# A change to a kernel

A Trainium2 kernel in Tile for eight cores. Each change is traced through the code before it is run; then its result is given, and at the end why.

## The inputs

From the reference program:

~~~python
D_MODEL = 1024
BATCH = 1
SEQ = 256
DEPTH = 1
D_MIX = D_MODEL
MOBA_HEADS = 8
MOBA_HEAD_DIM = 64
MOBA_WIDTH = MOBA_HEADS * MOBA_HEAD_DIM
MOBA_BLOCK = 256
MOBA_TOPK = 3
MOBA_QCHUNK = 128
ROPE_THETA = 500000.0
ROPE_DIM = MOBA_HEAD_DIM // 4
DN_HEADS = 4
DN_KEY_DIM = 128
DN_VAL_DIM = 128
DN_QK_WIDTH = DN_HEADS * DN_KEY_DIM
DN_WIDTH = DN_HEADS * DN_VAL_DIM
DN_CONV = 4
DN_CONV_CH = 2 * DN_QK_WIDTH + DN_WIDTH
DN_CHUNK = 64
IN_SPLITS = (MOBA_WIDTH, MOBA_WIDTH, MOBA_WIDTH, MOBA_WIDTH,
             DN_QK_WIDTH, DN_QK_WIDTH, DN_WIDTH, DN_WIDTH, DN_HEADS, DN_HEADS)
D_IN = sum(IN_SPLITS)
NORM_EPS = 1e-6
NEG_INF = -1e30
kernel_name = "hymba_moba_gated_deltanet_layer"
_drawn_inputs = setup_float32
def setup_float32(seed: int = 0) -> dict:
    key = jax.random.key(0)
    ks = jax.random.split(key, 12)
    f32 = jnp.float32
    nrm = lambda k_, shape: jax.random.normal(k_, shape, f32)
    x = nrm(ks[0], (BATCH, SEQ, D_MODEL))
    c = nrm(ks[1], (BATCH, D_MODEL))
    ada_w = nrm(ks[2], (DEPTH, D_MODEL, 3 * D_MODEL)) * (0.5 * D_MODEL ** -0.5)
    ada_b = 0.01 * nrm(ks[3], (DEPTH, 3 * D_MODEL))
    pre_norm_w = 1.0 + 0.02 * nrm(ks[4], (DEPTH, D_MODEL))
    post_norm_w = 1.0 + 0.02 * nrm(ks[5], (DEPTH, D_MODEL))
    w_in = nrm(ks[6], (DEPTH, D_MODEL, D_IN)) * D_MODEL ** -0.5
    conv_w = nrm(ks[7], (DEPTH, DN_CONV, DN_CONV_CH)) * DN_CONV ** -0.5
    a_log = jnp.log(jax.random.uniform(ks[8], (DEPTH, DN_HEADS), f32, 1.0, 16.0))
    dt = jnp.exp(jax.random.uniform(ks[9], (DEPTH, DN_HEADS), f32, math.log(0.001), math.log(0.1)))
    dt_bias = dt + jnp.log(-jnp.expm1(-dt))
    dn_norm_w = 1.0 + 0.02 * nrm(ks[10], (DEPTH, DN_VAL_DIM))
    w_out = nrm(ks[11], (DEPTH, D_MIX, D_MODEL)) * D_MIX ** -0.5
    return {"x": x, "c": c, "ada_w": ada_w, "ada_b": ada_b, "pre_norm_w": pre_norm_w,
            "post_norm_w": post_norm_w, "w_in": w_in, "conv_w": conv_w, "a_log": a_log,
            "dt_bias": dt_bias, "dn_norm_w": dn_norm_w, "w_out": w_out}
def setup_float32(seed=0):
    import zlib
    import numpy as np
    out = dict(_drawn_inputs(seed))
    spreads = {}
    factors = {'ada_b': 4.716, 'pre_norm_w': 6.122, 'post_norm_w': 22.603, 'dn_norm_w': 27.97}
    for name, (base, spread) in spreads.items():
        noise = np.random.default_rng([zlib.crc32(name.encode()), seed]).standard_normal(out[name].shape)
        drawn = base * np.exp(spread * noise) if base else spread * noise
        out[name] = __import__('jax').numpy.asarray(drawn.astype(out[name].dtype))
    for name, factor in factors.items():
        out[name] = (out[name] * factor).astype(out[name].dtype)
    return out
def setup_inputs():
    return {k: jnp.asarray(v).astype(jnp.bfloat16) for k, v in setup_float32(0).items()}
~~~

## The kernel

This version passes the check below. Lines that stand in the diff are not repeated here, as marked.

~~~python
import numpy as np
import ml_dtypes
import concourse.bass as bass
from concourse import mybir
BF = mybir.dt.bfloat16
F32 = mybir.dt.float32
ACT = mybir.ActivationFunctionType
OP = mybir.AluOpType
AX = mybir.AxisListType
GROUPS = [list(range(8))]
NEG = -1e30
def input_shard_spec():
    eight = ("core_a", "core_b", "hbm")
    return {"c": (None, eight), "ada_w": (None, eight, None)}
def _consts():
    i = np.arange(128)
    r, c = i[:, None], i[None, :]
    ident = np.eye(128)
    upper = (r <= c).astype(np.float64)
    ones = np.ones((128, 128))
    same = (r // 16) == (c // 16)
    bd = same.astype(np.float64)
    m_u = np.where(r <= c, 0.0, NEG)
    m_s = np.where(r > c, 0.0, -NEG)
    m_in = (same & (r > c)).astype(np.float64)
    m_int = (same & (r < c)).astype(np.float64)
    m_off = (~same & (r > c)).astype(np.float64)
    m_caus = np.where(r >= c, 0.0, NEG)
    i16 = ((i[:, None] % 16) == np.arange(16)[None, :]).astype(np.float64)
    perm = np.zeros((128, 128))
    for base in (0, 64):
        for a in range(8):
            perm[base + a + 8, base + a] = 1.0
            perm[base + a, base + a + 8] = 1.0
    blk = ((r % 32) == (c % 32)).astype(np.float64)
    t = np.arange(256, dtype=np.float64)
    inv = np.power(500000.0, -np.arange(0, 16, 2, dtype=np.float64) / 16.0)
    ang = t[None, :] * inv[:, None]
    cos = np.ones((128, 256))
    sin = np.zeros((128, 256))
    for base in (0, 64):
        cos[base : base + 8] = np.cos(ang)
        cos[base + 8 : base + 16] = np.cos(ang)
        sin[base : base + 8] = -np.sin(ang)
        sin[base + 8 : base + 16] = np.sin(ang)
    a = np.concatenate([upper, upper, ones, ones, m_u, m_s, m_in, m_int, m_off, bd, i16], axis=1)
    b = np.concatenate([m_caus, perm, blk, cos, sin], axis=1)
    f = lambda z: z.astype(ml_dtypes.bfloat16)
    return f(ident), f(a), f(b)
def kernel(tc, ins, outs):
    nc = tc.nc
    out = outs[0]
    ci, ca, cbm = _consts()
    ci_d = nc.inline_tensor(ci, name="ci")
    ca_d = nc.inline_tensor(ca, name="ca")
    cb_d = nc.inline_tensor(cbm, name="cbm")
    PE, DVE, SC, GP = nc.tensor, nc.vector, nc.scalar, nc.gpsimd
    ld = nc.sync.dma_start
    with tc.sbuf_pool(name="sb", bufs=1) as sb, tc.psum_pool(name="ps", bufs=1) as psp, tc.manual_schedule():
        bk = [psp.tile([128, 512], F32, name=f"bank{i}") for i in range(8)]
        def st(shape, dt=BF, name=None):
            return sb.tile(list(shape), dt, name=name)
        def mm(o, l, r, a=True, z=True, **kw):
            PE.matmul(o, lhsT=l, rhs=r, start=a, stop=z, **kw)
        def coll(out_t):
# ... lines 66 to 74 stand in the diff
        ld(out=x_sb[:, 0, :], in_=xr[:, 0, :])
        ld(out=x_sb[:, 1, :], in_=xr[:, 1, :])
        Ic = st([128, 128], name="Ic")
        ld(out=Ic[:], in_=ci_d[:, :])
        I = Ic[:]
        pid = nc.sync.partition_id()
        par = pid % 2
        hd = pid // 2
        h128 = hd * 128
        wr = ins["w_in"][0, :, :].rearrange("(c p) n -> p c n", p=128)
        wg = st([128, 8, 5], name="wg")
        ld(out=wg[:], in_=wr[:, :, bass.ds(hd + 4096, 5)])
        A = st([128, 1296], name="A")
        ld(out=A[:, 0:768], in_=ca_d[:, 0:768])
        Bc = st([128, 896], name="Bc")
        w1 = st([128, 8, 384], name="w1")
        w2 = st([128, 8, 128], name="w2")
        w3 = st([128, 8, 192], name="w3")
        wo = st([128, 8, 1024], name="wo")
        xg = st([128, 256], name="xg")
        mhalf = st([128, 2], F32, name="mhalf")
        GP.memset(mhalf[:], -0.5)
        phalf = st([128, 2], F32, name="phalf")
        GP.memset(phalf[:], 0.5)
        epsx = st([128, 1], F32, name="epsx")
# ... lines 100 to 107 stand in the diff
        gh128 = ghd * 128
        dpar = DVE.partition_id() % 2
        rows = st([44, 128], name="rows")
        cw3 = ins["conv_w"][0, :, :].rearrange("t (g n) -> t g n", g=3)
# ... lines 112 to 117 stand in the diff
        M_U, M_S = A[:, 512:640], A[:, 640:768]
        M_IN, M_INT, M_OFF, BD = A[:, 768:896], A[:, 896:1024], A[:, 1024:1152], A[:, 1152:1280]
        I16 = A[:, 1280:1296]
        ONE1 = A[:, 256:257]
        M_CAUS, PERM, BLK = Bc[:, 0:128], Bc[:, 128:256], Bc[:, 256:384]
        COS, SIN = Bc[:, 384:640], Bc[:, 640:896]
        ec = st([128, 1], F32, name="ec")
        SC.activation(ec[:], c_sb[:], ACT.Exp, scale=-1.0)
        DVE.tensor_scalar(ec[:], ec[:], 1.0, None, OP.add)
        DVE.reciprocal(ec[:], ec[:])
        scb = st([128, 1], name="scb")
        DVE.tensor_tensor(scb[:], ec[:], c_sb[:], OP.mult)
        pmod = bk[4]
# ... lines 131 to 175 stand in the diff
                junk2[:], x_sb[:, t, 512:1024], 1.0, x_sb[:, t, 512:1024], OP.mult, OP.mult,
                accum_out=ssx[:, 2 * t + 1 : 2 * t + 2],
            )
        def xadd(t):
            DVE.tensor_tensor(lnx[:, t : t + 1], ssx[:, 2 * t : 2 * t + 1], ssx[:, 2 * t + 1 : 2 * t + 2], OP.add)
        def xln(t):
            l1 = lnx[:, t : t + 1]
            SC.activation(l1, l1, ACT.Ln, scale=1.0 / 1024, bias=epsx[:])
            SC.activation(rsx[:, t : t + 1], l1, ACT.Exp, scale=-0.5)
        def xdg(t):
            DVE.tensor_scalar(dgx[:, t, :], I, rsx[:, t : t + 1], None, OP.mult)
# ... lines 187 to 196 stand in the diff
        xadd(1)
# ... lines 198 to 213 stand in the diff
        hT = st([128, 8, 256], name="hT")
        pg = bk[5]
        pk, pv, pq = bk[6][:, 0:256], bk[7][:, 0:256], bk[7][:, 256:512]
        for c in range(8):
            src = bk[c // 2][:, 256 * (c % 2) : 256 * (c % 2) + 256]
            sc, sh = msum[:, 8 + c : 9 + c], msum[:, c : c + 1]
            if c % 2 == 0:
                DVE.tensor_scalar(hT[:, c, :], src, sc, sh, OP.mult, OP.add)
            else:
                SC.activation(hT[:, c, :], src, ACT.Identity, scale=sc, bias=sh)
            for t in range(2):
                mm(pg[:, 8 * t : 8 * t + 5], hT[:, c, 128 * t : 128 * t + 128], wg[:, c, :], c == 0 and t == 0, c == 7 and t == 1)
            mm(pk, w1[:, c, 0:128], hT[:, c, :], c == 0, c == 7)
        def proj_f(p, w, lo, c0=0, c1=8):
            for c in range(c0, c1):
                mm(p, w[:, c, lo : lo + 128], hT[:, c, :], c == 0, c == 7)
        def conv(o, j):
            for t in range(4):
# ... lines 232 to 239 stand in the diff
        au = st([128, 2], F32, name="au")
        DVE.scalar_tensor_tensor(au[:], u[:], -1.0, u[:], OP.mult, OP.max)
        beta = st([128, 2], F32, name="beta")
        SC.activation(beta[:], pgv[:, :, 0], ACT.Exp, scale=-1.0)
        SC.activation(au[:], au[:], ACT.Exp, scale=-1.0)
# ... lines 245 to 257 stand in the diff
        for i, gg in enumerate((gh, gl)):
            mm(pC[:, 0:1], UPP, gg[:, 0:1], i == 0, i == 1)
        for i, gg in enumerate((gh, gl)):
            mm(pC[:, 1:2], ONES, gg[:, 0:1], i == 0, False)
            mm(pC[:, 1:2], UPP, gg[:, 1:2], False, i == 1)
        gc = st([128, 4], F32, name="gc")
        DVE.tensor_copy(gc[:, 0:2], pC)
        DVE.tensor_scalar(gc[:, 2:4], gc[:, 0:2], -1.0, None, OP.mult)
        pG2, pG = bk[1], bk[0]
        for i, gg in enumerate((gh, gl)):
            mm(pG2[:, 0:384], gg[:, 0:1].to_broadcast([128, 128]), UU_1, i == 0, False)
            mm(pG2[:, 256:384], gg[:, 1:2].to_broadcast([128, 128]), UPP, False, False)
        mm(pG2[:, 0:128], I, M_S, False, False)
        mm(pG2[:, 256:384], I, M_S, False, True)
        for i, gg in enumerate((gh, gl)):
            mm(pG[:, 0:384], gg[:, 0:1].to_broadcast([128, 128]), UU1, i == 0, False)
            mm(pG[:, 128:384], gg[:, 1:2].to_broadcast([128, 128]), UU, False, False)
# ... lines 275 to 287 stand in the diff
        SC.activation(DSf[:, 0:128], pG2[:, 0:128], ACT.Exp, bias=gc[:, 0:1], scale=-1.0)
        SC.activation(DSf[:, 128:384], pG2[:, 128:384], ACT.Exp, bias=gc[:, 1:2], scale=-1.0)
        DT = st([128, 3, 128], name="DT")
        DTf = DT[:].rearrange("p a b -> p (a b)")
        SC.activation(DTf[:, 0:256], pG[:, 0:256], ACT.Exp, bias=gc[:, 2:3])
        SC.activation(DTf[:, 256:384], pG[:, 256:384], ACT.Exp, bias=gc[:, 3:4])
        bc2 = lambda m: m.unsqueeze(1).to_broadcast([128, 2, 128])
        DIN = st([128, 2, 128], name="DIN")
        DTIN = st([128, 2, 128], name="DTIN")
        DOFF = st([128, 2, 128], name="DOFF")
        pA = bk[2]
        k0, k1 = kT[:, 0:128], kT[:, 128:256]
        mm(pA[:, 0:128], k0, k0)
        mm(pA[:, 128:256], k1, k1)
        mm(pA[:, 256:384], k1, k0)
        ksq = st([128, 256], name="ksq")
        DVE.tensor_tensor(ksq[:], kT, kT, OP.mult)
# ... lines 305 to 316 stand in the diff
        T = st([128, 2, 128], name="T1")
        pAd = pA[:, 0:256].rearrange("p (a b) -> p a b", a=2)
        DVE.tensor_tensor(K[:], pAd, DIN[:], OP.mult)
        DVE.tensor_scalar(sk[:], pS, 4e-6, None, OP.add)
        ss = st([128, 2], F32, name="ss")
        DVE.reciprocal(ss[:], sk[:])
        DVE.tensor_tensor(DTIN[:], DT[:, 0::2, :], bc2(M_INT), OP.mult)
        DVE.scalar_tensor_tensor(ss[:], ss[:], -1.0, beta[:], OP.mult, OP.mult)
        s_ = lambda b: ss[:, b : b + 1]
        for b in range(2):
            DVE.scalar_tensor_tensor(T[:, b, :], pAd[:, b, :], s_(b), DTIN[:, b, :], OP.mult, OP.mult)
# ... lines 328 to 334 stand in the diff
            for b in range(2):
                mm(p[:, 256 + 128 * b : 384 + 128 * b], T[:, b, :], K[:, b, :])
            if wantT:
                for b in range(2):
                    mm(p[:, 128 * b : 128 * b + 128], K[:, b, :], T[:, b, :])
        def rt_mm(i, K, RT):
            p = RTp[i % 2]
            for b in range(2):
                mm(p[:, 16 * b : 16 * b + 16], K[:, b, :], RT(b))
            return p
        def rt_ev(p, RT, nm):
            r = st([128, 2, 16], name=nm)
            for b in range(2):
                DVE.scalar_tensor_tensor(r[:, b, :], p[:, 16 * b : 16 * b + 16], s_(b), RT(b), OP.mult, OP.add)
            return r
        def tk_ev(p, i):
            K = st([128, 2, 128], name=f"K{i}")
            T = st([128, 2, 128], name=f"T{i}")
            SC.copy(fl(K[:]), p[:, 256:512])
            DVE.tensor_scalar(T[:, 0, :], p[:, 0:128], s_(0), None, OP.mult)
            SC.activation(T[:, 1, :], p[:, 128:256], ACT.Copy, scale=s_(1))
# ... lines 356 to 388 stand in the diff
            DVE.tensor_tensor(
                MT[:, b, :].rearrange("p (a j) -> p a j", j=16),
                RT8[:, b, :].unsqueeze(1).to_broadcast([128, 8, 16]),
                BD.rearrange("p (a j) -> p a j", j=16),
                OP.mult,
            )
        for t in range(2):
            SC.activation(BKt[:, t, :], pV[:, 128 * t : 128 * t + 128], ACT.Copy, scale=bs[:, t : t + 1])
        def y_mm(p, T, Y, add):
            for lo, n, b in ((0, 128, 0), (128, 256, 1)):
                if add:
                    mm(p[:, lo : lo + n], I, Y[:, lo : lo + n], True, False)
                mm(p[:, lo : lo + n], T[:, b, :], Y[:, lo : lo + n], not add, True)
        def ev(i, p, py, wantK):
            NT = st([128, 2, 128], name=f"NT{i}")
            Y = st([128, 384], name=f"Y{i}")
            NK = None
            if wantK:
                NK = st([128, 2, 128], name=f"NK{i}")
                SC.copy(fl(NK[:]), p[:, 256:512])
            for b in range(2):
                DVE.tensor_scalar(NT[:, b, :], p[:, 128 * b : 128 * b + 128], s_(b), None, OP.mult)
            SC.copy(Y[:, 128:384], py[:, 128:384])
            DVE.tensor_copy(Y[:, 0:128], py[:, 0:128])
            return NT, NK, Y
        p = bk[1]
        for b in range(2):
            mm(p[:, 128 * b : 128 * b + 128], KO[:, b, :], MT[:, b, :])
# ... lines 417 to 445 stand in the diff
        h2, cc2 = coll(gall[:])
        pgt = bk[0][:, 400:408]
        for m in range(8):
            mm(pgt[:, m : m + 1], ada[:, 2048 + 128 * m : 2048 + 128 * m + 128], scb[:])
        gpart = st([128, 8], F32, name="gpart")
        DVE.tensor_copy(gpart[:], pgt)
        inc = cc2.remote_dma_broadcast_einops(gall[:], gpart[:], remote_sem=cc2.sems[0], repeat="R p f -> S p R f")
        cc2.wait_inc(cc2.sems[0], inc, acquire=[gall[:]])
        h2.__exit__(None, None, None)
        oall = st([128, 8, 32], name="oall")
        h3, cc3 = coll(oall[:])
        cf32 = st([128, 256], F32, name="cf32")
        GP.tensor_copy(cf32[:, 0:128], I)
        GP.tensor_copy(cf32[:, 128:256], BLK)
        IF, BLKF = cf32[:, 0:128], cf32[:, 128:256]
        dnw = st([128, 64], name="dnw")
        GP.dma_start(out=dnw[:], in_=ins["dn_norm_w"][:, bass.ds(gpar * 64, 64)].to_broadcast([128, 64]))
        pnw = st([128, 256], name="pnw")
        for g in range(4):
            GP.dma_start(
                out=pnw[32 * g : 32 * g + 32, :],
                in_=ins["post_norm_w"][:, 256 * g : 256 * g + 256].to_broadcast([32, 256]),
            )
        p = bk[1]
# ... lines 470 to 479 stand in the diff
        mm(p[:, 128:256], Y4[:, 256:384], I, True, False)
# ... lines 481 to 506 stand in the diff
        mm(po[0][:, 0:128], PT[:, 0:128], U1[:])
        mm(po[1][:, 0:128], PT[:, 128:256], U1[:], True, False)
# ... lines 509 to 569 stand in the diff
        pgb = bk[2]
        gv = gsum[:].rearrange("p (g u) -> p u g", u=2)
        grep = st([128, 2, 4, 32], F32, name="grep")
# ... lines 573 to 578 stand in the diff
        for r in range(8):
            for g4 in range(4):
                mm(
                    py[32 * g4 : 32 * g4 + 32, 0:256], oall[:, r, :], wo[:, r, 256 * g4 : 256 * g4 + 256],
                    r == 0, r == 7, tile_position=(0, 32 * g4),
                )
        ysq = st([128, 1], F32, name="ysq")
        jy = st([128, 256], F32, name="jy")
        SC.activation(jy[:], py[:, 0:256], ACT.Square, accum_out=ysq[:])
        pys = bk[3]
        mm(pys[:, 0:1], BLKF, ysq[:])
        ry = st([128, 1], F32, name="ry")
        SC.activation(ry[:], pys[:, 0:1], ACT.Ln, scale=1.0 / 1024, bias=epsx[:])
        SC.activation(ry[:], ry[:], ACT.Exp, scale=-0.5)
        yg = st([128, 256], F32, name="yg")
        DVE.tensor_tensor(yg[:], py[:, 0:256], gp[:], OP.mult)
        fin = st([128, 256], name="fin")
        od = out[0, :, :].rearrange("(r t) n -> t r n", t=32)
        DVE.scalar_tensor_tensor(fin[:], yg[:], ry[:], xg[:], OP.mult, OP.add)
        incs = []
        for hf in range(2):
            s64 = slice(64 * hf, 64 * hf + 64)
            incs.append(
                cc4.remote_dma_broadcast_einops(
                    fall[s64], fin[s64, :], remote_sem=cc4.sems[hf], repeat="R p f -> S p R f"
                )
            )
        for hf in range(2):
            s64 = slice(64 * hf, 64 * hf + 64)
            cc4.wait_inc(cc4.sems[hf], incs[hf], acquire=[fall[s64]])
            for g in (2 * hf, 2 * hf + 1):
                e = nc.sync if g % 2 == 0 else SC
                e.dma_start(out=od[:, :, 256 * g : 256 * g + 256], in_=fall[32 * g : 32 * g + 32, :, :])
        h4.__exit__(None, None, None)
~~~

## The check

Each version is built for the chip and then run in the instruction-level simulator with its race detector on. The run must end, and the outputs must be finite and agree with the reference within bounds. A version can fail by a data race, a semaphore race, a deadlock, NaN or inf, wrong values, a read of memory that it has not written, or a refusal by the build. The simulator fills memory that was never written with NaN and refuses most reads of bytes that still belong to an earlier tile. Tile gives a tile its slot at its first write; tiles of one tag take their slots in the order in which the code first writes them, while other ready work may be reordered; a deadlock over slots is found when the kernel is built.

## Change 1, to the kernel above

~~~diff
--- before.py
+++ after.py
@@ -66,9 +66,10 @@
             h = tc.collective(replica_groups=GROUPS, shared_outs=[out_t], sems=1)
             return h, h.__enter__()
         ada = st([128, 3072], name="ada")
-        ld(out=ada[:, 0:2048], in_=ins["ada_w"][0, :, 0:2048])
+        ld(out=ada[:, 0:1024], in_=ins["ada_w"][0, :, 0:1024])
         c_sb = st([128, 1], name="c_sb")
         SC.dma_start(out=c_sb[:], in_=ins["c"][0, :].rearrange("(p o) -> p o", o=1))
+        ld(out=ada[:, 1024:2048], in_=ins["ada_w"][0, :, 1024:2048])
         SC.preload_act_table_set("natural_log_exp_and_others")
         x_sb = st([128, 2, 1024], name="x_sb")
         xr = ins["x"][0, :, :].rearrange("(t p) d -> p t d", p=128)
@@ -100,8 +101,6 @@
         GP.memset(epsx[:], 1e-6)
         pad = st([128, 3, 259], name="pad")
         GP.memset(pad[:, :, 0:3], 0.0)
-        mall = st([128, 8, 16], F32, name="mall")
-        h1, cc1 = coll(mall[:])
         gpid = GP.partition_id()
         gpar = gpid % 2
         ghd = gpid // 2
@@ -112,6 +111,11 @@
         GP.dma_start(out=rows[0:12, :], in_=cw3[:, :, bass.ds(gh128, 128)])
         GP.dma_start(out=rows[12:36, :], in_=ins["ada_b"][0, :].rearrange("(m p) -> m p", p=128))
         GP.dma_start(out=rows[36:44, :], in_=ins["pre_norm_w"][0, :].rearrange("(m p) -> m p", p=128))
+        adt = st([128, 2], name="adt")
+        GP.dma_start(out=adt[:, 0:1], in_=ins["a_log"][:, bass.ds(ghd, 1)].to_broadcast([128, 1]))
+        GP.dma_start(out=adt[:, 1:2], in_=ins["dt_bias"][:, bass.ds(ghd, 1)].to_broadcast([128, 1]))
+        mall = st([128, 8, 16], F32, name="mall")
+        h1, cc1 = coll(mall[:])
         UPP, UU1, UU = A[:, 128:256], A[:, 128:512], A[:, 0:256]
         UU_1 = A[:, 0:384]
         ONES = A[:, 256:384]
@@ -131,45 +135,12 @@
         for m in range(16):
             mm(pmod[:, m : m + 1], ada[:, 128 * m : 128 * m + 128], scb[:])
         mpart = st([128, 16], F32, name="mpart")
-        hold = DVE.tensor_copy(mpart[:], pmod[:, 0:16])
-        def warm(b, n):
-            for _ in range(n):
-                mm(b[:], ada[:, 0:128], ada[:, 0:512])
-        warm(bk[7], 5)
-        inc = cc1.remote_dma_broadcast_einops(mall[:], mpart[:], remote_sem=cc1.sems[0], repeat="R p f -> S p R f")
-        first = ld(out=w1[:, 0:4, 0:128], in_=wr[:, 0:4, bass.ds(h128 + 2560, 128)])
-        tc.add_manual_dep(
-            first.ins, hold.ins.name,
-            mybir.DependencyInfo(mybir.DependencyClass.Sync, mybir.DependencyReason.DATA), reason="order",
-        )
-        ld(out=w1[:, 4:8, 0:128], in_=wr[:, 4:8, bass.ds(h128 + 2560, 128)])
-        ld(out=w1[:, :, 256:384], in_=wr[:, :, bass.ds(h128 + 3072, 128)])
-        ld(out=A[:, 768:1296], in_=ca_d[:, 768:1296])
-        ld(out=w1[:, :, 128:256], in_=wr[:, :, bass.ds(h128 + 2048, 128)])
-        ld(out=w3[:, :, 0:64], in_=wr[:, :, bass.ds(pid * 64 + 1024, 64)])
-        ld(out=w3[:, :, 64:128], in_=wr[:, :, bass.ds(pid * 64 + 1536, 64)])
-        ld(out=w3[:, :, 128:192], in_=wr[:, :, bass.ds(pid * 64 + 3584, 64)])
-        ld(out=w2[:, :, 0:64], in_=wr[:, :, bass.ds(pid * 64, 64)])
-        ld(out=w2[:, :, 64:128], in_=wr[:, :, bass.ds(pid * 64 + 512, 64)])
-        ld(out=Bc[:], in_=cb_d[:, :])
-        ld(out=ada[:, 2048:3072], in_=ins["ada_w"][0, :, 2048:3072])
-        wsrc = ins["w_out"][0, :, :].rearrange("(s r p) n -> s p r n", s=2, p=64)
-        ld(out=wo[0:64, :, :], in_=wsrc[0])
-        ld(out=wo[64:128, :, :], in_=wsrc[1])
-        for g in range(4):
-            ld(out=xg[32 * g : 32 * g + 32, :], in_=ins["x"][0, bass.ds(pid * 32, 32), 256 * g : 256 * g + 256])
-        adt = st([128, 2], name="adt")
-        GP.dma_start(out=adt[:, 0:1], in_=ins["a_log"][:, bass.ds(ghd, 1)].to_broadcast([128, 1]))
-        GP.dma_start(out=adt[:, 1:2], in_=ins["dt_bias"][:, bass.ds(ghd, 1)].to_broadcast([128, 1]))
         ssx = st([128, 4], F32, name="ssx")
         junk = st([128, 512], F32, name="junk")
         junk2 = st([128, 512], F32, name="junk2")
         rsx = st([128, 2], F32, name="rsx")
         lnx = st([128, 2], F32, name="lnx")
         dgx = st([128, 2, 128], name="dgx")
-        prow = bk[4][:, 64:108]
-        mm(prow, rows[:], I[0:44, 0:44])
-        pc = st([128, 44], F32, name="pc")
         def xsq(t):
             SC.activation(junk[:], x_sb[:, t, 0:512], ACT.Square, accum_out=ssx[:, 2 * t : 2 * t + 1])
             DVE.scalar_tensor_tensor(
@@ -187,10 +158,40 @@
             for c in range(8):
                 o = 256 * (c % 2) + 128 * t
                 mm(bk[c // 2][:, o : o + 128], x_sb[:, t, 128 * c : 128 * c + 128], dgx[:, t, :])
+        xsq(0)
+        hold = DVE.tensor_copy(mpart[:], pmod[:, 0:16])
+        def warm(b, n):
+            for _ in range(n):
+                mm(b[:], ada[:, 0:128], ada[:, 0:512])
+        warm(bk[7], 5)
+        inc = cc1.remote_dma_broadcast_einops(mall[:], mpart[:], remote_sem=cc1.sems[0], repeat="R p f -> S p R f")
+        first = ld(out=w1[:, 0:4, 0:128], in_=wr[:, 0:4, bass.ds(h128 + 2560, 128)])
+        tc.add_manual_dep(
+            first.ins, hold.ins.name,
+            mybir.DependencyInfo(mybir.DependencyClass.Sync, mybir.DependencyReason.DATA), reason="order",
+        )
+        ld(out=w1[:, 4:8, 0:128], in_=wr[:, 4:8, bass.ds(h128 + 2560, 128)])
+        ld(out=w1[:, :, 256:384], in_=wr[:, :, bass.ds(h128 + 3072, 128)])
+        ld(out=A[:, 768:1296], in_=ca_d[:, 768:1296])
+        ld(out=w2[:, :, 0:64], in_=wr[:, :, bass.ds(pid * 64, 64)])
+        ld(out=w2[:, :, 64:128], in_=wr[:, :, bass.ds(pid * 64 + 512, 64)])
+        ld(out=Bc[:], in_=cb_d[:, :])
+        ld(out=w1[:, :, 128:256], in_=wr[:, :, bass.ds(h128 + 2048, 128)])
+        ld(out=w3[:, :, 0:64], in_=wr[:, :, bass.ds(pid * 64 + 1024, 64)])
+        ld(out=w3[:, :, 64:128], in_=wr[:, :, bass.ds(pid * 64 + 1536, 64)])
+        ld(out=w3[:, :, 128:192], in_=wr[:, :, bass.ds(pid * 64 + 3584, 64)])
+        ld(out=ada[:, 2048:3072], in_=ins["ada_w"][0, :, 2048:3072])
+        wsrc = ins["w_out"][0, :, :].rearrange("(s r p) n -> s p r n", s=2, p=64)
+        ld(out=wo[0:64, :, :], in_=wsrc[0])
+        ld(out=wo[64:128, :, :], in_=wsrc[1])
+        for g in range(4):
+            ld(out=xg[32 * g : 32 * g + 32, :], in_=ins["x"][0, bass.ds(pid * 32, 32), 256 * g : 256 * g + 256])
         cc1.wait_inc(cc1.sems[0], inc, acquire=[mall[:]])
         h1.__exit__(None, None, None)
         msum = st([128, 16], F32, name="msum")
-        xsq(0)
+        prow = bk[4][:, 64:108]
+        mm(prow, rows[:], I[0:44, 0:44])
+        pc = st([128, 44], F32, name="pc")
         xadd(0)
         xsq(1)
         xln(0)
@@ -198,16 +199,12 @@
         xdg(0)
         xln(1)
         DVE.tensor_copy(pc[:], prow)
+        xdg(1)
         DVE.tensor_reduce(msum[:], mall[:].rearrange("p r f -> p f r"), AX.X, OP.add)
         DVE.tensor_tensor(msum[:], msum[:], pc[:, 12:28], OP.add)
-        xdg(1)
         DVE.scalar_tensor_tensor(msum[:, 8:16], msum[:, 8:16], 1.0, pc[:, 36:44], OP.add, OP.mult)
-        ea = st([128, 1], F32, name="ea")
-        SC.activation(ea[:], adt[:, 0:1], ACT.Exp)
-        dtf = st([128, 1], F32, name="dtf")
-        DVE.tensor_copy(dtf[:], adt[:, 1:2])
         dgw = st([128, 12, 128], name="dgw")
-        for g3 in (1, 2, 0):
+        for g3 in (1, 2):
             for t in range(4):
                 j = 3 * t + g3
                 GP.tensor_scalar(dgw[:, j, :], I, pc[:, j : j + 1], None, OP.mult)
@@ -232,8 +229,12 @@
                 mm(o, dgw[:, 3 * t + [2, 1, 0][j], :], pad[:, j, t : t + 256], t == 0, t == 3)
         proj_f(pv, w1, 256)
         SC.copy(pad[:, 1, 3:259], pk)
-        ck, cv, cq = bk[4][:, 0:256], bk[6][:, 0:256], bk[0][:, 0:256]
+        ck, cv, cq = bk[4][:, 0:256], bk[6][:, 0:256], bk[7][:, 0:256]
         conv(ck, 1)
+        ea = st([128, 1], F32, name="ea")
+        SC.activation(ea[:], adt[:, 0:1], ACT.Exp)
+        dtf = st([128, 1], F32, name="dtf")
+        DVE.tensor_copy(dtf[:], adt[:, 1:2])
         pgv = pg[:, 0:16].rearrange("p (t f) -> p t f", t=2)
         u = st([128, 2], F32, name="u")
         DVE.tensor_scalar(u[:], pgv[:, :, 4], dtf[:], None, OP.add)
@@ -245,13 +246,15 @@
         SC.activation(au[:], au[:], ACT.Ln, bias=1.0)
         SC.preload_act_table_set("exp_and_others")
         g = st([128, 2], F32, name="g")
-        DVE.tensor_copy(pad[:, 0, 3:259], pv)
+        for t in range(4):
+            DVE.tensor_scalar(dgw[:, 3 * t, :], I, pc[:, 3 * t : 3 * t + 1], None, OP.mult)
         DVE.scalar_tensor_tensor(g[:], u[:], 0.0, au[:], OP.max, OP.add)
         DVE.tensor_scalar(g[:], g[:], ea[:], -1.0, OP.mult, OP.mult)
         gh = st([128, 2], name="gh")
         gl = st([128, 2], name="gl")
         DVE.tensor_copy(gh[:], g[:])
         DVE.tensor_tensor(gl[:], g[:], gh[:], OP.subtract)
+        DVE.tensor_copy(pad[:, 0, 3:259], pv)
         DVE.tensor_scalar(beta[:], beta[:], 1.0, None, OP.add)
         DVE.reciprocal(beta[:], beta[:])
         pC = bk[5][:, 16:18]
@@ -275,13 +278,14 @@
         mm(pG[:, 0:128], I, M_U, False, False)
         mm(pG[:, 256:384], I, M_U, False, True)
         conv(cv, 0)
+        pm = bk[5][:, 256:512]
+        proj_f(pm, w2, 0)
         th = [st([128, 256], F32, name=f"th{j}") for j in range(3)]
         act = st([128, 3, 256], name="act")
         vT, kT, qT = act[:, 0, :], act[:, 1, :], act[:, 2, :]
         def silu2(j, c):
             SC.activation(th[j][:], c, ACT.Tanh, scale=0.5)
             DVE.scalar_tensor_tensor(act[:, j, :], th[j][:], 1.0, c, OP.add, OP.mult)
-        proj_f(pq, w1, 128)
         silu2(1, ck)
         DS = st([128, 3, 128], name="DS")
         DSf = DS[:].rearrange("p a b -> p (a b)")
@@ -305,12 +309,20 @@
         pS = bk[3][:, 64:66]
         for t in range(2):
             mm(pS[:, t : t + 1], ksq[:, 128 * t : 128 * t + 128], ONE1)
+        qk = st([128, 256], name="qk")
+        SC.copy(qk[:], pm)
         SC.activation(th[0][:], cv, ACT.Tanh, scale=0.5)
-        ptm = bk[5][:, 0:384]
+        rt = st([128, 256], name="rt")
+        qc = st([128, 256], name="qc")
+        mq = st([64, 256], name="mq")
+        mk = st([64, 256], name="mk")
+        proj_f(pq, w1, 128)
+        prm = bk[5][:, 0:256]
+        mm(prm, PERM, qk[:])
+        ptm = bk[0][:, 0:384]
         def proj_t(t, c0=0, c1=8):
             for c in range(c0, c1):
                 mm(ptm[:, 192 * t : 192 * t + 192], hT[:, c, 128 * t : 128 * t + 128], w3[:, c, :], c == 0, c == 7)
-        proj_t(0)
         DVE.tensor_tensor(DIN[:], DS[:, 0::2, :], bc2(M_IN), OP.mult)
         sk = st([128, 2], F32, name="sk")
         K = st([128, 2, 128], name="K1")
@@ -328,7 +340,8 @@
         bs = st([128, 2], F32, name="bs")
         GP.tensor_scalar(bs[:], sk[:], 0.25, None, OP.mult)
         GP.tensor_tensor(bs[:], bs[:], phalf[:], OP.pow)
-        GP.tensor_tensor(DOFF[:], DS[:, 0::2, :], bc2(M_OFF), OP.mult)
+        GP.tensor_tensor(qc[:], qk[:], COS, OP.mult)
+        DVE.tensor_tensor(rt[:], prm, SIN, OP.mult)
         fl = lambda z: z.rearrange("p a b -> p (a b)")
         RTp = [bk[3][:, 0:32], bk[3][:, 32:64]]
         def tk_mm(p, T, K, wantT=True):
@@ -356,33 +369,51 @@
             return T, K
         tk_mm(bk[4], T, K)
         pr = rt_mm(1, K, lambda b: I16)
-        proj_t(1, 0, 4)
+        T2, K2 = tk_ev(bk[4], 2)
         SC.copy(pad[:, 2, 3:259], pq)
-        T2, K2 = tk_ev(bk[4], 2)
         RT1 = rt_ev(pr, lambda b: I16, "RT1")
-        DVE.scalar_tensor_tensor(vT, th[0][:], 1.0, cv, OP.add, OP.mult)
+        DVE.tensor_tensor(mq[:], qc[0:64, :], rt[0:64, :], OP.add)
+        DVE.tensor_tensor(mk[:], qc[64:128, :], rt[64:128, :], OP.add)
         tk_mm(bk[1], T2, K2)
         pr = rt_mm(2, K2, lambda b: RT1[:, b, :])
-        conv(cq, 2)
+        og = st([128, 2, 128], name="og")
+        P = st([128, 384], name="P")
+        mx = st([128, 2], F32, name="mx")
+        sm = st([128, 2], F32, name="sm")
+        sp = bk[5]
+        for t in range(2):
+            lo, n = 128 * t, 128 * (t + 1)
+            mm(sp[:, lo : lo + n], mq[:, 128 * t : 128 * t + 128], mk[:, 0:n], True, False)
+            mm(sp[:, lo + n - 128 : lo + n], I, M_CAUS, False, True)
         T4, K4 = tk_ev(bk[1], 4)
         RT2 = rt_ev(pr, lambda b: RT1[:, b, :], "RT2")
         KO = st([128, 2, 128], name="KO")
         BKt = st([128, 3, 128], name="BKt")
+        DVE.tensor_tensor(DOFF[:], DS[:, 0::2, :], bc2(M_OFF), OP.mult)
         DVE.tensor_tensor(KO[:], pAd, DOFF[:], OP.mult)
+        DVE.scalar_tensor_tensor(vT, th[0][:], 1.0, cv, OP.add, OP.mult)
         tk_mm(bk[4], T4, K4, False)
         pr = rt_mm(3, K4, lambda b: RT2[:, b, :])
         pV = bk[6][:, 0:256]
         for t in range(2):
             mm(pV[:, 128 * t : 128 * t + 128], vT[:, 128 * t : 128 * t + 128], I)
-        proj_t(1, 4, 8)
+        conv(cq, 2)
         K8 = st([128, 2, 128], name="K8")
         SC.copy(fl(K8[:]), bk[4][:, 256:512])
         RT4 = rt_ev(pr, lambda b: RT2[:, b, :], "RT4")
-        SC.activation(th[2][:], cq, ACT.Tanh, scale=0.5)
+        for t in range(2):
+            lo, n = 128 * t, 128 * (t + 1)
+            SC.activation(
+                P[:, lo : lo + n], sp[:, lo : lo + n], ACT.Exp, bias=mx[:, t : t + 1], scale=0.125,
+                accum_out=sm[:, t : t + 1],
+            )
         DVE.tensor_tensor(BKt[:, 2, :], pA[:, 256:384], DS[:, 1, :], OP.mult)
+        for t in range(2):
+            lo, n = 128 * t, 128 * (t + 1)
+            DVE.tensor_reduce(mx[:, t : t + 1], sp[:, lo : lo + n], AX.X, OP.max)
+        DVE.tensor_scalar(mx[:], mx[:], -0.125, None, OP.mult)
         pr = rt_mm(4, K8, lambda b: RT4[:, b, :])
-        pm = bk[7][:, 0:256]
-        proj_f(pm, w2, 0, 0, 4)
+        proj_t(0)
         RT8 = rt_ev(pr, lambda b: RT4[:, b, :], "RT8")
         MT = st([128, 2, 128], name="MT")
         for b in range(2):
@@ -417,29 +448,25 @@
         for b in range(2):
             mm(p[:, 256 + 128 * b : 384 + 128 * b], MT[:, b, :], KO[:, b, :])
         y_mm(bk[4], MT, fl(BKt[:]), False)
-        proj_f(pm, w2, 0, 4, 8)
+        proj_t(1)
         NT, NK, Y = ev(1, p, bk[4], True)
         ptv = ptm.rearrange("p (t f) -> p t f", t=2)
         gz = st([128, 2, 128], name="gz")
         mvs = st([128, 2, 64], name="mvs")
         thg = st([128, 2, 128], F32, name="thg")
-        SC.activation(thg[:], ptv[:, :, 64:192], ACT.Tanh, scale=0.5)
+        SC.activation(th[2][:], cq, ACT.Tanh, scale=0.5)
         DVE.scalar_tensor_tensor(qT, th[2][:], 1.0, cq, OP.add, OP.mult)
         tk_mm(bk[2], NT, NK)
         y_mm(bk[3], NT, Y, True)
-        pP = bk[0][:, 0:384]
-        mm(pP[:, 0:256], k0, qT)
-        mm(pP[:, 256:384], k1, qT[:, 128:256])
+        pPT = bk[6]
+        for j in range(3):
+            mm(pPT[:, 128 * j : 128 * j + 128], P[:, 128 * j : 128 * j + 128], I)
         NT2, NK2, Y2 = ev(2, bk[2], bk[3], True)
-        qk = st([128, 256], name="qk")
-        SC.copy(qk[:], pm)
-        pr = bk[6][:, 256:512]
-        mm(pr, PERM, qk[:])
-        rt = st([128, 256], name="rt")
-        qc = st([128, 256], name="qc")
-        GP.tensor_tensor(qc[:], qk[:], COS, OP.mult)
+        PmT = st([128, 384], name="PmT")
+        DVE.tensor_copy(PmT[:], pPT[:, 0:384])
         qsq = st([128, 256], name="qsq")
         GP.tensor_tensor(qsq[:], qT, qT, OP.mult)
+        SC.activation(thg[:], ptv[:, :, 64:192], ACT.Tanh, scale=0.5)
         DVE.tensor_copy(mvs[:], ptv[:, :, 0:64])
         DVE.scalar_tensor_tensor(gz[:], thg[:], 1.0, ptv[:, :, 64:192], OP.add, OP.mult)
         gall = st([128, 8, 8], F32, name="gall")
@@ -470,10 +497,12 @@
         for b in range(2):
             mm(p[:, 128 * b : 128 * b + 128], NK2[:, b, :], NT2[:, b, :])
         y_mm(bk[4], NT2, Y2, True)
+        pP = bk[7][:, 0:384]
+        mm(pP[:, 0:256], k0, qT)
+        mm(pP[:, 256:384], k1, qT[:, 128:256])
         NT4, _, Y4 = ev(3, p, bk[4], False)
-        DVE.tensor_tensor(rt[:], pr, SIN, OP.mult)
-        mq = st([64, 256], name="mq")
-        mk = st([64, 256], name="mk")
+        GP.tensor_scalar(dnw[:], dnw[:], -0.5, None, OP.mult)
+        GP.tensor_tensor(gz[:, :, 64:128], gz[:, :, 64:128], dnw[:].unsqueeze(1).to_broadcast([128, 2, 64]), OP.mult)
         p = bk[2]
         mm(p[:, 0:128], I, Y4[:, 0:128], True, False)
         mm(p[:, 0:128], NT4[:, 0, :], Y4[:, 0:128], False, True)
@@ -481,26 +510,24 @@
         mm(p[:, 128:256], Y4[:, 256:384], NT4[:, 1, :], False, True)
         mm(p[:, 256:384], I, Y4[:, 128:256], True, False)
         mm(p[:, 256:384], NT4[:, 1, :], Y4[:, 128:256], False, True)
-        DVE.tensor_tensor(mq[:], qc[0:64, :], rt[0:64, :], OP.add)
-        DVE.tensor_tensor(mk[:], qc[64:128, :], rt[64:128, :], OP.add)
         U1 = st([128, 128], name="U1")
         ZY = st([128, 256], name="ZY")
         PT = st([128, 384], name="PT")
         SC.copy(ZY[:], p[:, 128:384])
         DVE.tensor_scalar(U1[:], p[:, 0:128], s_(0), None, OP.mult)
         DVE.tensor_tensor(PT[:], pP, DTf, OP.mult)
-        og = st([128, 2, 128], name="og")
-        P = st([128, 384], name="P")
-        mx = st([128, 2], F32, name="mx")
-        sm = st([128, 2], F32, name="sm")
-        sp = bk[7]
         pS2 = bk[6][:, 0:2]
         for t in range(2):
             mm(pS2[:, t : t + 1], qsq[:, 128 * t : 128 * t + 128], ONE1)
-        for t in range(2):
-            lo, n = 128 * t, 128 * (t + 1)
-            mm(sp[:, lo : lo + n], mq[:, 128 * t : 128 * t + 128], mk[:, 0:n], True, False)
-            mm(sp[:, lo + n - 128 : lo + n], I, M_CAUS, False, True)
+        pom = bk[0]
+        for t in range(2):
+            for j in range(t + 1):
+                mm(
+                    pom[:, 64 * t : 64 * t + 64], PmT[:, 128 * (t + j) : 128 * (t + j) + 128], mvs[:, j, :],
+                    j == 0, j == t,
+                )
+        DVE.tensor_scalar(sm[:], sm[:], 2.0, None, OP.mult)
+        DVE.reciprocal(sm[:], sm[:])
         mm(bk[3][:, 0:128], I, ZY[:, 128:256], True, False)
         mm(bk[3][:, 0:128], ZY[:, 0:128], U1[:], False, True)
         po = [bk[4], bk[1]]
@@ -509,61 +536,14 @@
         U2 = st([128, 128], name="U2")
         DVE.tensor_scalar(U2[:], bk[3][:, 0:128], s_(1), None, OP.mult)
         mm(po[1][:, 0:128], PT[:, 256:384], U2[:], False, True)
+        for t in range(2):
+            DVE.scalar_tensor_tensor(
+                og[:, t, 0:64], pom[:, 64 * t : 64 * t + 64], sm[:, t : t + 1], gz[:, t, 0:64], OP.mult, OP.mult
+            )
         fo = st([128, 2], F32, name="fo")
         jk = st([128, 128], F32, name="jk")
         eo = st([128, 2], F32, name="eo")
-        for t in range(2):
-            lo, n = 128 * t, 128 * (t + 1)
-            DVE.tensor_reduce(mx[:, t : t + 1], sp[:, lo : lo + n], AX.X, OP.max)
-        DVE.tensor_scalar(mx[:], mx[:], -0.125, None, OP.mult)
         DVE.tensor_scalar(eo[:], pS2, 4e-6, 1.28e-4, OP.add, OP.mult)
-        SC.preload_act_table_set("natural_log_exp_and_others")
-        for t in range(2):
-            SC.activation(jk[:], po[t][:, 0:128], ACT.Square, accum_out=fo[:, t : t + 1])
-        for t in range(2):
-            lo, n = 128 * t, 128 * (t + 1)
-            SC.activation(
-                P[:, lo : lo + n], sp[:, lo : lo + n], ACT.Exp, bias=mx[:, t : t + 1], scale=0.125,
-                accum_out=sm[:, t : t + 1],
-            )
-        for t in range(2):
-            SC.activation(fo[:, t : t + 1], fo[:, t : t + 1], ACT.Ln, scale=1.0 / 128, bias=eo[:, t : t + 1])
-        SC.activation(fo[:], fo[:], ACT.Exp, scale=-0.5)
-        DVE.scalar_tensor_tensor(
-            gz[:, :, 64:128], gz[:, :, 64:128], -0.5, dnw[:].unsqueeze(1).to_broadcast([128, 2, 64]), OP.mult, OP.mult
-        )
-        pPT = bk[0]
-        for j in range(3):
-            mm(pPT[:, 128 * j : 128 * j + 128], P[:, 128 * j : 128 * j + 128], I)
-        PmT = st([128, 384], name="PmT")
-        DVE.tensor_copy(PmT[:], pPT[:, 0:384])
-        for t in range(2):
-            DVE.scalar_tensor_tensor(
-                og[:, t, 64:128], po[t][:, bass.ds(dpar * 64, 64)], fo[:, t : t + 1], gz[:, t, 64:128], OP.mult, OP.mult
-            )
-        DVE.tensor_scalar(sm[:], sm[:], 2.0, None, OP.mult)
-        DVE.reciprocal(sm[:], sm[:])
-        pom = bk[7]
-        pOT = bk[6]
-        payload = st([128, 8, 32], name="payload")
-        for t in range(2):
-            for j in range(t + 1):
-                mm(
-                    pom[:, 64 * t : 64 * t + 64], PmT[:, 128 * (t + j) : 128 * (t + j) + 128], mvs[:, j, :],
-                    j == 0, j == t,
-                )
-        for t in range(2):
-            DVE.scalar_tensor_tensor(
-                og[:, t, 0:64], pom[:, 64 * t : 64 * t + 64], sm[:, t : t + 1], gz[:, t, 0:64], OP.mult, OP.mult
-            )
-            mm(pOT[:, 128 * t : 128 * t + 128], og[:, t, :], I)
-        DVE.tensor_copy(payload[:].rearrange("p a b -> p (a b)"), pOT[:, 0:256])
-        inc = cc3.remote_dma_broadcast_einops(oall[:], payload[:], remote_sem=cc3.sems[0], rearrange="R p S f -> S p R f")
-        cc3.wait_inc(cc3.sems[0], inc, acquire=[oall[:]])
-        h3.__exit__(None, None, None)
-        fall = st([128, 8, 256], name="fall")
-        h4 = tc.collective(replica_groups=GROUPS, shared_outs=[fall[:]], sems=2)
-        cc4 = h4.__enter__()
         gsum = st([128, 8], F32, name="gsum")
         DVE.tensor_reduce(gsum[:], gall[:].rearrange("p r f -> p f r"), AX.X, OP.add)
         DVE.tensor_tensor(gsum[:], gsum[:], pc[:, 28:36], OP.add)
@@ -573,6 +553,27 @@
         for uu in range(2):
             DVE.tensor_copy(grep[:, uu, :, :], gv[:, uu, :].unsqueeze(2).to_broadcast([128, 4, 32]))
             mm(pgb[:, 128 * uu : 128 * uu + 128], grep[:, uu, :, :].rearrange("p a b -> p (a b)"), IF)
+        SC.preload_act_table_set("natural_log_exp_and_others")
+        for t in range(2):
+            SC.activation(jk[:], po[t][:, 0:128], ACT.Square, accum_out=fo[:, t : t + 1])
+        for t in range(2):
+            SC.activation(fo[:, t : t + 1], fo[:, t : t + 1], ACT.Ln, scale=1.0 / 128, bias=eo[:, t : t + 1])
+        SC.activation(fo[:], fo[:], ACT.Exp, scale=-0.5)
+        for t in range(2):
+            DVE.scalar_tensor_tensor(
+                og[:, t, 64:128], po[t][:, bass.ds(dpar * 64, 64)], fo[:, t : t + 1], gz[:, t, 64:128], OP.mult, OP.mult
+            )
+        pOT = bk[6]
+        payload = st([128, 8, 32], name="payload")
+        for t in range(2):
+            mm(pOT[:, 128 * t : 128 * t + 128], og[:, t, :], I)
+        DVE.tensor_copy(payload[:].rearrange("p a b -> p (a b)"), pOT[:, 0:256])
+        inc = cc3.remote_dma_broadcast_einops(oall[:], payload[:], remote_sem=cc3.sems[0], rearrange="R p S f -> S p R f")
+        cc3.wait_inc(cc3.sems[0], inc, acquire=[oall[:]])
+        h3.__exit__(None, None, None)
+        fall = st([128, 8, 256], name="fall")
+        h4 = tc.collective(replica_groups=GROUPS, shared_outs=[fall[:]], sems=2)
+        cc4 = h4.__enter__()
         gp = st([128, 256], F32, name="gp")
         DVE.tensor_tensor(gp[:], pgb[:, 0:256], pnw[:], OP.mult)
         py = bk[5]
~~~

### Trace

1. Hunks in order.
 - 66: the `ada` load is split into columns 0:1024 and 1024:2048.
 - 100/112: `mall` and `coll` move after the `rows` loads; `adt` loads move up.
 - 131/187: `xsq(0)`, `hold`, `warm`, the broadcast and weight loads are re-placed; `prow` in bank 4 moves after `h1.__exit__`.
 - 198: `xdg(1)` goes earlier; `ea`/`dtf` leave; GP builds `dgw` for g3 1 and 2 only.
 - 232/245: `cq` goes to bank 7; `ea`/`dtf` return; DVE builds `dgw[:, 3 * t, :]`; the pad 0 copy is later.
 - 275/305: `pm` is in bank 5 columns 256:512, `prm` in bank 5 columns 0:256, `ptm` in bank 0.
 - 328/356: rotary work, `sp` in bank 5, `P`, `mx`, `sm`, `conv(cq, 2)`, `proj_t(0)` are re-placed.
 - 417/470: `proj_t(1)`, `pPT` in bank 6, `PmT`, `pP` in bank 7, `dnw` scaled on GP.
 - 481 to 573: `pom` in bank 0, the old softmax block removed, gate work moved before the payload.

2. Does the split of `ada` leave a column unloaded? The two loads cover 0:1024 and 1024:2048, and `mm(pmod[:, m : m + 1], ada[:, 128 * m : 128 * m + 128], scb[:])` reads up to column 2047 at m = 15. `warm` reads columns 0:512. All loaded first.

3. Is `mall` opened before its use? `h1, cc1 = coll(mall[:])` now precedes `cc1.remote_dma_broadcast_einops(mall[:], mpart[:], ...)`, and `hold` writes `mpart` before that send. `cc1.wait_inc(..., acquire=[mall[:]])` still precedes the `tensor_reduce` into `msum`. One increment, one wait, unchanged.

4. Is `pc` ready for its readers? `mm(prow, rows[:], I[0:44, 0:44])` then `DVE.tensor_copy(pc[:], prow)` come before the `msum` adds. `prow` starts a group in bank 4, which clears that bank's written bits, but each `pmod` matmul is complete by itself and `mpart` has been copied. Harmless.

5. Is every `dgw` slice written? `conv` reads `dgw[:, 3 * t + [2, 1, 0][j], :]`: j = 1 reads 1, 4, 7, 10; j = 0 reads 2, 5, 8, 11; j = 2 reads 0, 3, 6, 9. GP writes the first two sets with g3 = 1, 2. The new DVE loop writes 0, 3, 6, 9, ahead of `conv(cq, 2)`. The pad 0 copy from `pv` remains ahead of `conv(cv, 0)`. Sound.

6. Bank 5 now carries `pg` 0:16, `pC` 16:18, `pm` 256:512, then `prm` 0:256, then `sp`. `gc` copies `pC` before `proj_f(pm, w2, 0)`, and the `u` and `beta` reads of `pg` come earlier still. `SC.copy(qk[:], pm)` precedes `mm(prm, PERM, qk[:])`; `DVE.tensor_tensor(rt[:], prm, SIN, OP.mult)` precedes the `sp` matmuls. For t = 0, `sp` covers 0:128; for t = 1, 128:384, with the mask at 256:384. Each group ends before the next starts, so no `first_mm` clears an open group, which is the hazard the Trainium skill's PSUM page describes. Tile adds the cross-engine waits per bank.

7. Bank 7: `pv`, `pq`, `cq` and `pP` follow one another. `pv` is copied to pad 0 and `pq` to pad 2 before `conv(cq, 2)`; `th[2]` and `qT` read `cq` before `mm(pP[:, 0:256], k0, qT)`. Bank 0: the `DTf` activations read `pG` before `proj_t(0)`. The printed `ptv` reads precede `pgt` and `pom`. These overlaps are all in program order.

8. Rotary operands: `qc` is made on GP from SBUF `qk` and `COS`; `rt` on DVE has one PSUM input; `mq` and `mk` read both after. GP touches no PSUM, as the engine requires. `Bc` is loaded in the load block earlier.

9. The softmax was moved. Does `mx` have a writer before its first reader? The old order was `tensor_reduce` into `mx`, `tensor_scalar` by -0.125, then the `Exp`. The new text, after `RT4`, has first
 `SC.activation(P[:, lo : lo + n], sp[:, lo : lo + n], ACT.Exp, bias=mx[:, t : t + 1], scale=0.125, ...)`
 for t = 0 and 1, and only afterwards
 `DVE.tensor_reduce(mx[:, t : t + 1], sp[:, lo : lo + n], AX.X, OP.max)` and `DVE.tensor_scalar(mx[:], mx[:], -0.125, None, OP.mult)`.

10. Could another line write `mx` between its creation and that read? `mx = st([128, 2], F32, name="mx")` stands in the same hunk. What follows is `sm`, the `sp` matmuls, `tk_ev`, `rt_ev`, `KO`, `BKt`, `DOFF`, `vT`, `tk_mm`, `rt_mm`, `pV`, `conv(cq, 2)`, `K8`, `RT4`: all printed in one unbroken hunk, and none names `mx`. The helpers write `K`, `T` and `r` tiles of their own.

11. Could the dependency tracking reverse the order? Tracking follows the order of the text: the activation reads `mx` first, so the reduce is a later writer that must wait for it, a write after a read. The block is under `tc.manual_schedule()`, and nothing printed orders the reduce before the activation. The activation for t = 0 therefore takes a `[128, 1]` bias from bytes that have had no write at all; t = 1 does the same with the second column. The tile does not even have a first write to give it a slot. On every schedule this is a read of unwritten memory; the NaN fill would make `P` and `sm` NaN if it went on.

12. Remaining places, briefly. `PmT` is copied from `pPT` before `pS2` reuses bank 6. `dnw` is scaled once by -0.5 and multiplied into `gz[:, :, 64:128]`, the same product as before. `gall` is waited on before `gsum`. `payload` comes after both halves of `og`. Sends and waits on `cc3` and `cc4` are unaltered. No second fault shows.

13. Weighing: the rearranged banks close through copies ahead of reuse. The `Exp` on `mx` does not close; it is certain and comes before any result leaves the core. The forecast is a read of never-written memory, with NaN as the form it would take if the read itself were let through.

Verdict before the run: it reads memory that it has not written, or goes out of bounds (chance of passing: 3 in 100).

### Result

The version read memory that it had not written, or went out of bounds.

~~~text
concourse.bass_interp.WorkerFailure: Worker process crashed during simulation: 1 (exit code 1), 2 (exit code 1), 3 (exit code 1), 4 (exit code 1), 5 (exit code 1), 6 (exit code 1), 7 (exit code 1), 8 (exit code 1)
Worker 1 raised RuntimeError: Attempt to read data for sbuf tensor mx_441 (id: 72) accessed memory that's uninitialized
(The other workers' errors are in this exception's `raised`, and on stderr.)
~~~

## Trying a fix

Steps 9 to 11 found this fault: the message's uninitialized sbuf tensor mx_441 is the `mx` tile that the early `Exp` takes as `bias`. The repair must put both reduces and the scaling by -0.125 before that activation; moving only the activation keeps the softmax early.

~~~diff
--- before.py
+++ after.py
@@ -402,4 +402,9 @@
         SC.copy(fl(K8[:]), bk[4][:, 256:512])
         RT4 = rt_ev(pr, lambda b: RT2[:, b, :], "RT4")
+        DVE.tensor_tensor(BKt[:, 2, :], pA[:, 256:384], DS[:, 1, :], OP.mult)
+        for t in range(2):
+            lo, n = 128 * t, 128 * (t + 1)
+            DVE.tensor_reduce(mx[:, t : t + 1], sp[:, lo : lo + n], AX.X, OP.max)
+        DVE.tensor_scalar(mx[:], mx[:], -0.125, None, OP.mult)
         for t in range(2):
             lo, n = 128 * t, 128 * (t + 1)
@@ -408,9 +413,4 @@
                 accum_out=sm[:, t : t + 1],
             )
-        DVE.tensor_tensor(BKt[:, 2, :], pA[:, 256:384], DS[:, 1, :], OP.mult)
-        for t in range(2):
-            lo, n = 128 * t, 128 * (t + 1)
-            DVE.tensor_reduce(mx[:, t : t + 1], sp[:, lo : lo + n], AX.X, OP.max)
-        DVE.tensor_scalar(mx[:], mx[:], -0.125, None, OP.mult)
         pr = rt_mm(4, K8, lambda b: RT4[:, b, :])
         proj_t(0)
~~~

Both columns of `mx` are now written and scaled before the `Exp` reads them, so Tile makes the activation wait for the Vector engine. The reduces depend only on `sp`, so no waiting cycle arises, and `P` and `sm` are still written before `pPT` and the doubling of `sm`. No tile or count changes. The remaining risk is a second fault in the regrouped banks 0, 5, 6 and 7 that the crash hid; their printed readers all precede reuse, so it weighs little. Chance of passing: 92 in 100.

The patched version passed the check.

The run confirms that writing and scaling `mx` before the `Exp` is enough for the check, and that no second fault stopped it; the patched version was not run on a chip. The patch cures the fault with the one order the softmax needs. The `Exp` now waits for the Vector engine, and the early softmax and regrouped banks stay. No hunk was tested alone. The printed code shows no other place to mend.

## Why change 1 failed

The deciding rule is the check's: the simulator refuses an activation's read of a `bias` from memory that was never written. Dependencies follow the order of the text, so a writer printed below its reader only waits for that reader. Before the change the reduce and the scaling stood above the `Exp`, and that order alone protected the bias, -0.125 times each row's maximum.

On a chip (not run) the bias would be whatever bytes lay there. The ScalarE page gives `func(scale * in + bias)`, so each row of `P` and its sum `sm` carry the same factor, which the later multiplication by the reciprocal of `sm` largely cancels for a moderate bias. A NaN or very large leftover would ruin the row through NaN, overflow or a zero sum. The result therefore depends on leftovers, so harm is possible and not merely a checker's objection.

The trace in hindsight. The forecast was right. Steps 9 and 10 decided it, by quoting the `Exp` that takes `bias=mx[:, t : t + 1]` ahead of the `tensor_reduce` and checking the lines between.

Step 11 is false in "does not even have a first write to give it a slot": `mx` has one, the later `tensor_reduce`, and the build gave a program that ran as far as the read. The accurate statement is that the first write comes after the first read.

The `dgw` index sets of step 5 and the `sp` ranges of step 6 (0:128, 128:384, mask 256:384) recount correctly. The patched version differs from the failing one only in the softmax order and passed, so the simulator did not object to the bank reuse in steps 6 and 7. Step 13 is too wide in "before any result leaves the core": the partial sums in `mpart` are sent through `cc1` earlier, and the `Exp` depends on them through `msum` and `hT`. The phrase holds for `payload` and for `out`.

To carry over. When code is moved in pieces, check that the bytes each instruction reads, here `mx` used as an activation bias, are written above that read in the new text, because dependency tracking turns a late writer into a write after the read.
